# A change to a kernel

A Trainium2 kernel in Tile. Each change is traced through the code before it is run; then its result is given, and at the end why.

## The inputs

From the reference program:

~~~python
D_MODEL = 1024
BATCH = 1
SEQ = 1024
DEPTH = 1
DEC_BATCH = 8
DEC_SEQ = 8
PAST_LEN = 2048
PAGE_SIZE = 128
SSM_WIDTH = D_MODEL // 2
SSM_GROUP = 16
SSM_GROUPS = SSM_WIDTH // SSM_GROUP
SSM_STATE = 64
DT_MIN = 0.001
DT_MAX = 0.1
N_HEADS = 8
Q_LORA = 384
KV_LORA = 256
QK_NOPE = 64
QK_ROPE = 32
QK_HEAD = QK_NOPE + QK_ROPE
V_HEAD = 64
ROPE_THETA = 10000.0
ATTN_SCALE = QK_HEAD ** -0.5
Q_BLOCK = 128
D_FF = ((8 * D_MODEL // 3 + 255) // 256) * 256
PLE_DIM = 256
EPS = 1e-6
SPLIT_POINTS = (SSM_WIDTH,
                SSM_WIDTH + Q_LORA,
                SSM_WIDTH + Q_LORA + KV_LORA,
                SSM_WIDTH + Q_LORA + KV_LORA + QK_ROPE,
                SSM_WIDTH + Q_LORA + KV_LORA + QK_ROPE + D_MODEL)
D_IN = SPLIT_POINTS[-1] + D_MODEL
kernel_name = 'hybrid_s5_mla_decoder_step'
_first_inputs = setup_inputs
_narrow_inputs = setup_inputs
~~~

The reference program's inputs, by name, type and shape:

~~~text
x_prompt: float32 [1, 1024, 1024]
x_sample: float32 [8, 8, 1024]
p_prompt: float32 [1, 1, 1024, 256]
p_sample: float32 [1, 8, 8, 256]
cache_ckv: float32 [1, 160, 128, 256]
cache_kpe: float32 [1, 160, 128, 32]
state_ssm_re: float32 [1, 8, 32, 64]
state_ssm_im: float32 [1, 8, 32, 64]
page_table: int32 [8, 16]
norm_attn_g: float32 [1, 1024]
w_in: float32 [1, 1024, 3232]
q_norm_g: float32 [1, 384]
w_uq: float32 [1, 384, 8, 96]
kv_norm_g: float32 [1, 256]
w_uk: float32 [1, 256, 8, 64]
w_uv: float32 [1, 256, 8, 64]
q_norm_nope_g: float32 [1, 64]
q_norm_rope_g: float32 [1, 16]
k_norm_nope_g: float32 [1, 64]
k_norm_rope_g: float32 [1, 16]
ssm_lam_re: float32 [1, 32, 64]
ssm_lam_im: float32 [1, 32, 64]
ssm_log_dt: float32 [1, 32]
ssm_b_re: float32 [1, 32, 64, 16]
ssm_b_im: float32 [1, 32, 64, 16]
ssm_c_re: float32 [1, 32, 16, 64]
ssm_c_im: float32 [1, 32, 16, 64]
ssm_d: float32 [1, 512]
w_glu: float32 [1, 512, 512]
w_branch_a: float32 [1, 512, 1024]
w_branch_b: float32 [1, 512, 1024]
w_out: float32 [1, 1024, 1024]
norm_ffn_g: float32 [1, 1024]
w_gate: float32 [1, 1024, 2816]
w_up: float32 [1, 1024, 2816]
w_down: float32 [1, 2816, 1024]
norm_ple_g: float32 [1, 1024]
w_ple_gate: float32 [1, 1024, 1024]
w_ple: float32 [1, 256, 1024]
~~~

## The kernel

This version passes the check below. Parts that the changes do not touch are left out, as marked.

~~~python
import math
from collections import deque
from contextlib import ExitStack
import numpy as np
import concourse.bass as bass
import concourse.tile as tile
from concourse import mybir
from concourse._compat import with_exitstack
F32 = mybir.dt.float32
F32R = mybir.dt.float32r
I32 = mybir.dt.int32
AF = mybir.ActivationFunctionType
ALU = mybir.AluOpType
AX = mybir.AxisListType
PSUM = bass.MemoryType.PSUM
DRAM = bass.MemoryType.DRAM
SEQ = 1024
NB = 8
NQ = 8
NS = NB * NQ
NT = SEQ + NS
CH = ((0, 368), (368, 728), (728, 1088))
TOK = [128 * i for i in range(8)] + [NT - 128]
NTT = 9
NCHK = NT // 8
NPC = SEQ // 8
NH = 8
NPAGE = 16
NBLK = NPAGE + 1
REC = 672
FT = 22
FBLK = (4, 4, 4, 4, 3, 3)
EPS = 1e-6
SCALE = 96 ** -0.5
NEG = -1e30
MAGIC = 12582912.0
TWO_PI = 6.283185005187988
N_SLOTS = 38
WRB = 2
SW0 = 11
WT = (5, 1, 6, 4, 9, 3, 1, 17, 11)
PVLAG = 3
WQ0 = 7
WS = 1
KY = (1, 2, 1, 2)
VQ = 1
SY = (2, 1, 2, 5, 3, 2)
SQE = 1
DPW = (6, 8, 4)
ZPRE = 10
CY = (1.5,)
CW = (1, 1, 2, 4, 3, 2, 1, 2, 2, 2, 3)
QKLAG = 2
WC = (4.5, 0.5, 0, 1)
ULAG = 2
AY = (5, 1, 1)
PPS = 2
QKORD = (7, 6, 5, 4, 2, 3, 1, 0)
PTN = 4
NYP = (1, 2, 2)
ORD = 'stp'
PPG = 4
LY = (1,)
LV = 2
PSL = 2
PLD = 9
NLAG = 3
NRING = 4
NLD = 2
HT2 = NT // 2
HT4 = NT // 4
U_FF = 53
U_DN = U_FF + 2 * (FT - 1)
PROD = ((1, "a", 1), (2, "b", 1), (6, "a", 0), (7, "a", 0), (5, "c", 1), (3, "c", 0), (4, "a", 0))
class Arena:
    def __init__(self, pool, n):
        self.q = deque()
        self.total = 0
        self.tags = {}
        self.live = {}
        self.n = 0
        self.grow(pool, n)
    def get(self, shape, dt=F32, name="t"):
        if not self.q:
            raise RuntimeError("arena full: " + " ".join(sorted(self.live.values())))
        tag = self.q.popleft()
        self.n += 1
        nm = f"{name}_{self.n}"
        t = tag[0].tile(list(shape), dt, name=nm, tag=tag[1])
        self.tags[id(t)] = (tag, t)
        self.live[id(t)] = name
        return t
    def free(self, *ts):
        for t in ts:
            if isinstance(t, (list, tuple)):
                self.free(*t)
                continue
            tag, _ = self.tags.pop(id(t))
            del self.live[id(t)]
            self.q.append(tag)
    def grow(self, pool, n):
        for i in range(n):
            self.q.append((pool, f"s{self.total + i}"))
        self.total += n
def f(ap):
    return ap.bitcast(F32)
@with_exitstack
def body(ctx, tc, I, O):
    nc = tc.nc
    V, A, G, PE, SP = nc.vector, nc.scalar, nc.gpsimd, nc.tensor, nc.sync
    ctx.enter_context(tc.manual_schedule())
    cp = ctx.enter_context(tc.tile_pool(name="const", bufs=1))
    wp = ctx.enter_context(tc.tile_pool(name="wp", bufs=2))
    dr = ctx.enter_context(tc.tile_pool(name="dram", bufs=1, space=DRAM))
    cnt = [0]
    def T(pool, shape, dt=F32, name="c", tag=None, **k):
        cnt[0] += 1
        nm = f"{name}{cnt[0]}"
        return pool.tile(list(shape), dt, name=nm, tag=tag or nm, **k)
    cst = T(cp, list(I["cst"].shape), name="cst")
    col = 0
    def cslice(n):
        nonlocal col
        s = cst[:, col:col + n]
        col += n
        return s
# ... lines 127 to 147 left out
    NU = wsrc.shape[0]
    raws, his, los = {}, {}, {}
    nxt = {"load": 0, "split": 0, "blk": 0, "end": U_FF}
    def w_load():
        u = nxt["load"]
        if u < nxt["end"] and u < nxt["split"] + WRB:
            raws[u] = T(wp, [128, 8, 128], F32, "wr", tag="wr", bufs=WRB)
            SP.dma_start(raws[u], wsrc[u])
            nxt["load"] = u + 1
# ... lines 157 to 169 left out
    def w_block():
        b = nxt["blk"]
        nxt["blk"] = b + 1
        u, i = divmod(b, 8)
        if i == 0:
            while nxt["split"] <= min(u + 1, nxt["end"] - 1):
                w_split()
        return his[u][:, i, :], los[u][:, i, :]
    def w_unit():
        nxt["blk"] = -(-nxt["blk"] // 8) * 8
        w = w_block()
        u = nxt["blk"] // 8
        nxt["blk"] += 7
        return his[u].rearrange("p b c -> p (b c)"), los[u].rearrange("p b c -> p (b c)")
    side = []
    def spawn(gen, wait=0):
        side.append([gen, wait])
    def tick(n=1):
        for s in list(side):
            s[1] -= n
            if s[1] <= 0:
                try:
                    s[1] = next(s[0]) or 1
                except StopIteration:
                    side.remove(s)
    def drain():
        while side:
            tick(1000)
    sb = ctx.enter_context(tc.tile_pool(name="sb", bufs=1))
    S = Arena(sb, N_SLOTS)
    def split(hi, lo, x, g=None, leng=None):
        if g is None:
            A.activation(hi, x, AF.Copy)
            (leng or V).tensor_tensor(lo, x, f(hi), op=ALU.subtract)
        else:
            A.activation(hi, x, AF.Copy, scale=g)
            V.scalar_tensor_tensor(lo, x, g, f(hi), op0=ALU.mult, op1=ALU.subtract)
    def mm3(ps, xh, xl, first, last, w=None, chunks=CH, tk=True):
        wh, wl = w or w_block()
        for j, (a, b) in enumerate(((wh, xh), (wh, xl), (wl, xh))):
            for c, (c0, c1) in enumerate(chunks):
                PE.matmul(ps[c][:, :c1 - c0], a, b[:, c0:c1], start=first and j == 0, stop=last and j == 2)
        if tk:
            tick()
    def rsqrt(out, x, n, t1, t2):
        V.tensor_scalar(t1, x, 1.0 / n, EPS, op0=ALU.mult, op1=ALU.add)
        V.tensor_scalar(out.bitcast(I32), t1.bitcast(I32), -0.5, 1597463007.0, op0=ALU.mult, op1=ALU.add)
        for _ in range(3):
            V.tensor_tensor(t2, out, out, op=ALU.mult)
            V.scalar_tensor_tensor(t2, t2, -0.5, t1, op0=ALU.mult, op1=ALU.mult)
            V.scalar_tensor_tensor(out, t2, 1.5, out, op0=ALU.add, op1=ALU.mult)
    def small(shape, dt=F32):
        return T(cp, shape, dt, "sm", tag="sm%d" % int(np.prod(shape[1:])), bufs=2 if np.prod(shape[1:]) > 200 else 4)
    def token_sums(x, y=1):
        yield y
        p = m1()
        for t in range(NTT):
            PE.matmul(p[:, t * 2:t * 2 + 2], x[:, TOK[t]:TOK[t] + 128], ones[:, 0:2], start=True, stop=True)
        S.free(x)
        return p[:, :NTT * 2].rearrange("p (t n) -> p t n", n=2)
    def run(gen):
        try:
            while True:
                next(gen)
        except StopIteration as e:
            return e.value
    def row_bcast(psget, cols, out):
        for t0, t1 in ((0, 4), (4, 8), (8, 9)):
            p = psget()
            for t in range(t0, t1):
                PE.transpose(p[:, (t - t0) * 128:(t - t0 + 1) * 128], cols[:, t:t + 1].to_broadcast([128, 128]), ident)
            if t0 < 8:
                A.activation(out[:, t0 * 128:t1 * 128], p, AF.Copy)
            else:
                A.activation(out[:, 1024:1088], p[:, 64:128], AF.Copy)
    def stats(acc, n, out, rb, y=(1, 1, 2)):
        if len(acc) > 1:
            V.tensor_tensor(acc[0], acc[0], acc[1], op=ALU.add)
            S.free(acc[1])
        yield y[0]
        p = yield from token_sums(acc[0], y[1])
        rsqrt(out, p[:, :, 0], n, small([128, NTT]), small([128, NTT]))
        yield y[2]
        row_bcast(m1, out, rb)
    def sum_squares(k, x, acc):
        if k < 2:
            A.activation(acc[k], x, AF.Square)
        else:
            s = S.get([128, NT], name="sq")
            A.activation(s, x, AF.Square)
            V.tensor_tensor(acc[k % 2], acc[k % 2], s, op=ALU.add)
            S.free(s)
# ... lines 262 to 268 left out
    pM = ctx.enter_context(tc.tile_pool(name="psM", bufs=1, space=PSUM))
    psA = tc.tile_pool(name="psA", bufs=1, space=PSUM)
    pA = psA.__enter__()
    mi = [0]
    def d3():
        return [T(pA, [128, 512], F32, "d", tag="d", bufs=6) for _ in range(3)]
    def m1(tag=None):
        mi[0] += 1
        return T(pM, [128, 512], F32, "m", tag=tag or ("mA", "mB")[mi[0] % 2])
    onesr = T(cp, [128, 8], F32R, name="onesr")
    ind8r = T(cp, [128, 32], F32R, name="ind8r")
# ... lines 280 to 299 left out
    def u_raw(m):
        t = S.get([128, NT], name="ur")
        for c, (c0, c1) in enumerate(CH):
            A.activation(t[:, c0:c1], ps2[m][c][:, :c1 - c0], AF.Copy)
        uraw.append(t)
# ... lines 305 to 332 left out
    def mtile(evac):
        ps = d3()
        for k in range(8):
            mm3(ps, xh[k], xl[k], k == 0, k == 7)
        evac(ps)
    def ev_gate(m, dst):
        def ev(ps):
            t = S.get([128, NT], name="gt")
            for c, (c0, c1) in enumerate(CH):
                V.tensor_tensor(t[:, c0:c1], ps[c][:, :c1 - c0], Rb[:, c0:c1], op=ALU.mult)
            A.activation(t, t, AF.Sigmoid)
            G.dma_start(dst[m], t)
            S.free(t)
        return ev
    def u_store(m, src):
        t = S.get([128, 8, NCHK], name="u")
        for c, (c0, c1) in enumerate(CH):
            V.tensor_tensor(t[:, :, c0 // 8:c1 // 8].rearrange("p s j -> p j s"),
                            src[c].rearrange("p (j s) -> p j s", s=8),
                            Rb[:, c0:c1].rearrange("p (j s) -> p j s", s=8), op=ALU.mult)
        G.dma_start(uS[m].rearrange("p (s j) -> p s j", s=8), t)
        S.free(t)
    def ev_u(m):
        def ev(ps):
            if m == 2:
                for i in range(2):
                    u_store(i, [uraw[i][:, c0:c1] for c0, c1 in CH])
                    S.free(uraw[i])
            u_store(m, [ps[c][:, :c1 - c0] for c, (c0, c1) in enumerate(CH)])
        return ev
    Cab = S.get([128, 2, 32, 16], name="Cab")
    SP.dma_start(Cab, I["Cab"])
    SM = {}
    def ssm_tables():
# ... lines 367 to 369 left out
        def tiny(dt=F32):
            tn[0] += 1
            if dt is F32:
                return tp[(tn[0] - 1) // 32][:, (tn[0] - 1) % 32, :]
            return T(cp, [128, 32], dt, "tr")
        def tt(a, b, op, out=None):
            o = tiny() if out is None else out
            V.tensor_tensor(o, a, b, op=op)
            return o
        def frac(p):
            k = tiny()
            V.tensor_scalar(k, p, MAGIC, MAGIC, op0=ALU.add, op1=ALU.subtract)
            return tt(p, k, ALU.subtract)
        def fine_exp(out, x, sh):
            b = [S.get(sh, name="fe") for _ in range(4)]
            ki = S.get(sh, I32, name="fi")
            y, k, r, p = b
            V.tensor_scalar(y, x, -87.0, 88.0, op0=ALU.max, op1=ALU.min)
            V.tensor_scalar(k, y, 1.4426950408889634, MAGIC, op0=ALU.mult, op1=ALU.add)
            V.tensor_scalar(k, k, MAGIC, None, op0=ALU.subtract)
# ... lines 390 to 412 left out
        def ts(a, c):
            o = tiny()
            V.tensor_scalar(o, a, c, None, op0=ALU.mult)
            return o
# ... lines 417 to 422 left out
        V.tensor_scalar(t1h, tot, 3072.0, 3072.0, op0=ALU.add, op1=ALU.subtract)
# ... lines 424 to 431 left out
        def wrap():
            V.tensor_scalar(kk, ph, MAGIC, MAGIC, op0=ALU.add, op1=ALU.subtract)
            V.tensor_tensor(ph, ph, kk, op=ALU.subtract)
# ... lines 435 to 440 left out
        V.tensor_tensor(ph, ph, kk2, op=ALU.add)
# ... lines 442 to 444 left out
        V.tensor_scalar(ph2, ph, 0.25, None, op0=ALU.add)
        V.tensor_scalar(kk2, ph2, MAGIC, MAGIC, op0=ALU.add, op1=ALU.subtract)
        V.tensor_tensor(ph2, ph2, kk2, op=ALU.subtract)
# ... lines 448 to 462 left out
        V.tensor_scalar(Prs, Pr, sgn, None, op0=ALU.mult)
        V.tensor_scalar(Pin, Pi, -1.0, None, op0=ALU.mult)
        V.tensor_scalar(PiS, Pi, nsgn, None, op0=ALU.mult)
# ... lines 466 to 475 left out
        V.tensor_scalar(f2, fi, nsgn, None, op0=ALU.mult)
# ... lines 477 to 479 left out
        BB = S.get([128, 2, 32, 16], name="BB")
# ... lines 481 to 490 left out
    def ssm_block(q):
# ... lines 492 to 498 left out
        X = [S.get([128, 4, 9, 16], name="X") for _ in range(2)]
# ... lines 500 to 508 left out
        Y = S.get([128, 8, 8, 16], name="Y")
        Y2 = S.get([128, 8, 8, 16], name="Y2")
        by = [128, 8, 8, 16]
        V.tensor_tensor(Y, BB[:, 0, gs, None, :].to_broadcast(by), Pr[:, gs, 0:8, None].to_broadcast(by), op=ALU.mult)
        V.tensor_tensor(Y2, BB[:, 1, gs, None, :].to_broadcast(by), PiS[:, gs, 0:8, None].to_broadcast(by), op=ALU.mult)
        V.tensor_tensor(Y, Y, Y2, op=ALU.add)
# ... lines 515 to 518 left out
        for hf in range(2):
            kp = S.get([16, 4, 240], name="kp")
            G.memset(kp[:, :, 0:112], 0.0)
            p = m1()
            for i in range(4):
                g = 4 * hf + i
# ... lines 525 to 530 left out
            if WS & 1:
                yield 1
            p = m1()
            for i in range(4):
                PE.transpose(p[:, i * 128:(i + 1) * 128], Y[:, 4 * hf + i].rearrange("p s c -> p (s c)"), ident)
# ... lines 536 to 546 left out
        V.tensor_tensor(Tc, Ac, Bc, op=ALU.mult)
        V.tensor_tensor(t1, As, Bs, op=ALU.mult)
        V.tensor_tensor(Tc, Tc, t1, op=ALU.subtract)
        yield 1
        V.tensor_tensor(Ts, As, Bc, op=ALU.mult)
        V.tensor_tensor(t2, Ac, Bs, op=ALU.mult)
        V.tensor_tensor(Ts, Ts, t2, op=ALU.add)
# ... lines 554 to 558 left out
        for g in range(0, 8, 3):
            n = min(3, 8 - g)
            p = m1()
            for i in range(n):
                PE.matmul(p[:, i * NCHK:(i + 1) * NCHK], Mi[:, g + i, :], ug[:, g + i, :], start=True, stop=True)
# ... lines 564 to 570 left out
        def rot(src):
            V.tensor_tensor(f3(t1), src, f3(Tc), op=ALU.mult)
            V.tensor_tensor(f3(t2)[0:64], src[64:128], f3(Ts)[64:128], op=ALU.mult)
            V.tensor_tensor(f3(t2)[64:128], src[0:64], f3(Ts)[0:64], op=ALU.mult)
        rot(vp)
        V.tensor_tensor(t1, t1, t2, op=ALU.add)
# ... lines 577 to 592 left out
        V.tensor_tensor(e1, e1, e2, op=ALU.add)
# ... lines 594 to 597 left out
        for g in range(0, 8, 3):
            n = min(3, 8 - g)
            p = m1()
            for i in range(n):
                o = p[:, i * NCHK:(i + 1) * NCHK]
# ... lines 603 to 628 left out
    def ssm_all():
        yield from ssm_tables()
        for q in range(4):
            yield from ssm_block(q)
        S.free(SM["st"], SM["ct"], SM["pw"], SM["pw2"], SM["BB"], spA, Cab)
        SP.dma_start(O["ssm"], fin)
# ... lines 635 to 642 left out
    def ev_kv(ps):
        t = S.get([128, NT], name="kvr")
        for c, (c0, c1) in enumerate(CH):
            V.tensor_tensor(t[:, c0:c1], ps[c][:, :c1 - c0], Rb[:, c0:c1], op=ALU.mult)
        kvr.append(t)
    def ev_kr(ps):
        for j in range(2):
            t = S.get([48, NT], name="kpr")
            for c, (c0, c1) in enumerate(CH):
                V.tensor_tensor(t[:, c0:c1], ps[c][64 * j:64 * j + 48, :c1 - c0], Rb[64 * j:64 * j + 48, c0:c1],
                                op=ALU.mult)
            kpr.append(t)
# ... lines 655 to 673 left out
    def q_stats():
        pq = yield from token_sums(qacc[0], 3)
        r2 = small([128, NTT])
        V.tensor_tensor(r2, Rt, Rt, op=ALU.mult)
        V.tensor_tensor(r2, r2, pq[:, :, 0], op=ALU.mult)
        rsqrt(F1, r2, 384, small([128, NTT]), small([128, NTT]))
        V.tensor_tensor(F1, F1, Rt, op=ALU.mult)
        V.tensor_tensor(F2, F1, F1, op=ALU.mult)
# ... lines 682 to 686 left out
    def kv_latent():
# ... lines 688 to 694 left out
        for k in range(2):
# ... lines 696 to 704 left out
            yield 2
            pc = m1()
            PE.transpose(pc[:, 0:128], c[:, NT - 128:NT], ident)
            kc = slice(128 * k, 128 * k + 128)
# ... lines 709 to 713 left out
    KR = {}
# ... lines 715 to 721 left out
        V.tensor_tensor(r, x, cs[0], op=ALU.mult)
        G.tensor_tensor(sw, sw, cs[1], op=ALU.mult)
        yield 2
        V.tensor_tensor(r, r, sw, op=ALU.add)
# ... lines 726 to 759 left out
    def head_sums(sqs, out, y):
# ... lines 761 to 768 left out
        yield y
        p = m1()
        for t in range(NTT):
            PE.transpose(p[:, t * 8:(t + 1) * 8], row[:, TOK[t]:TOK[t] + 128], ident[0:8, 0:8])
# ... lines 773 to 777 left out
    def sq_split(x, ind):
        k = x.shape[0]
        hl = [S.get([k, NT], F32R, "sq") for _ in range(2)]
        split(hl[0], hl[1], x)
        S.free(x)
        sqs.extend((y, ind) for y in hl)
# ... lines 784 to 799 left out
    def k_rows():
        for t0 in (0, 4):
            p = m1()
            for t in range(4):
                PE.transpose(p[0:8, t * 128:(t + 1) * 128], rk[:, t0 + t, :], ident)
            cs = slice(t0 * 128, t0 * 128 + 512)
            split(rkr[0][:, cs], rkr[1][:, cs], p[0:8])
    def rk_rows(t0, hx):
        p = m1()
        for j in range(2):
            PE.matmul(p, hx, rkr[j][:, t0 * 128:t0 * 128 + 512], start=j == 0, stop=j == 1)
        return p
    def k_scale(m):
        for t0 in (0, 4):
            cs = slice(t0 * 128, t0 * 128 + 512)
            V.tensor_tensor(Kraw[m][:, cs], Kraw[m][:, cs], rk_rows(t0, hxr[:, 128 * m:128 * m + 128]), op=ALU.mult)
    def k_rope(r):
        x = S.get([128, SEQ], name="kr")
        for t0 in (0, 4):
            cs = slice(t0 * 128, t0 * 128 + 512)
            V.tensor_tensor(x[:, cs], kgt[:, cs], rk_rows(t0, hxr[:, 256 * r:256 * r + 256:2]), op=ALU.mult)
        yield 1
        h = S.get([128, SEQ], F32R, "krh")
        l = S.get([128, SEQ], F32R, "krl")
        split(h, l, x)
        for i, y in enumerate((h, l)):
            SP.dma_start(krS[i, r], f(y))
        S.free(x, h, l)
    Qraw = []
    HT = {}
# ... lines 830 to 837 left out
        V.scalar_tensor_tensor(Ql, q, g_qnope, f(Qh), op0=ALU.mult, op1=ALU.subtract)
# ... lines 839 to 843 left out
        (G if m else V).tensor_tensor(Kl, kk, f(Kh), op=ALU.subtract)
# ... lines 845 to 863 left out
    def k_side():
        yield from head_sums(sqs, ssk, KY[0])
        rsqrt(rk, ssk, 96, small([128, NTT, 8]), small([128, NTT, 8]))
        yield KY[1]
        k_rows()
# ... lines 869 to 878 left out
    def first_pair():
        while not Qraw or not {"qrope", "k0"} <= flags:
            yield 1
        yield from pair_prep(0)
        flags.add("prep")
# ... lines 884 to 925 left out
    V.tensor_tensor(ssq, ssq, F2[:, :, None].to_broadcast(b98), op=ALU.mult)
    rsqrt(rq, ssq, 96, small([128, NTT, 8]), small([128, NTT, 8]))
    V.scalar_tensor_tensor(rq, rq, SCALE, F1[:, :, None].to_broadcast(b98), op0=ALU.mult, op1=ALU.mult)
    nrq = T(cp, [128, NTT, 8], name="nrq")
    V.tensor_scalar(nrq, rq, -1.0, None, op0=ALU.mult)
    psA.__exit__(None, None, None)
    psC = tc.tile_pool(name="psC", bufs=1, space=PSUM, reuse_waits="tile")
# ... lines 933 to 935 left out
    def p_set(j):
        P = [S.get([128, 1024], name="P") for _ in range(4)]
        Pa.append(P)
        Pt.append([P[0][:, 0:128], P[1][:, 0:256], P[2][:, 0:384], Px[:, 512 * j:512 * j + 512], P[2][:, 384:1024],
                   P[1][:, 256:1024], P[0][:, 128:1024], P[3][:, 0:1024]])
    p_set(0)
    idr = T(cp, [128, 128], F32R, name="idr", tag="idr")
    A.activation(idr, ident, AF.Copy)
    cmr = T(cp, [128, 128], F32R, name="cmr", tag="cmr")
    A.activation(cmr, cmask, AF.Copy)
    Vt = []
    wuvh, wuvl = (w.rearrange("p (k c) -> p k c", k=2) for w in w_unit())
    def values(t):
        p = T(pC, [128, 512], F32, "PT", tag="PT", bufs=2)
        for k in range(2):
            for j, (a, b) in enumerate(((ch, wuvh), (ch, wuvl), (cl, wuvh))):
                PE.matmul(p, a[k][:, t * 128:(t + 1) * 128], b[:, k, :], start=k == 0 and j == 0, stop=k == 1 and j == 2)
        v = S.get([128, 8, 128], F32R, "V")
        Vt.append(v)
        yield
        pv = p.rearrange("p (h d) -> p h d", h=8)
        A.activation(v[:, :, 0:64], pv, AF.Copy)
        V.tensor_tensor(v[:, :, 64:128], pv, f(v)[:, :, 0:64], op=ALU.subtract)
    ptn = [0]
    def qk(h, i):
        Qh, Ql, Kh, Kl = HT[h]
        n = (i + 1) * 128
        s = T(pC, [128, 1024], F32, "S", tag="S", bufs=2)
        q0 = i * 128
        for c0 in range(0, n, 512):
            c1 = min(n, c0 + 512)
            for j, (a, b) in enumerate(((Qh, Kh), (Qh, Kl), (Ql, Kh))):
                PE.matmul(s[:, c0:c1], a[0:96, q0:q0 + 128], b[0:96, c0:c1], start=j == 0, stop=j == 2 and c1 < n)
        PE.matmul(s[:, q0:q0 + 128], idr, cmr, start=False, stop=True)
        sm = T(cp, [128, 4], F32, "sm4", tag="sm4", bufs=8)
        V.tensor_reduce(sm[:, 0:1], s[:, :n], axis=AX.X, op=ALU.max)
        V.tensor_tensor(sm[:, 1:2], sm[:, 0:1], nrq[:, i, h:h + 1], op=ALU.mult)
        for _ in range(QKLAG):
            yield
        P = Pt[h % 2][i]
        A.activation(P, s[:, :n], AF.Exp, bias=sm[:, 1:2], scale=rq[:, i, h:h + 1], accum_out=sm[:, 2:3])
        V.reciprocal(sm[:, 3:4], sm[:, 2:3])
        G.tensor_scalar(P, P, sm[:, 3:4], 1.0, op0=ALU.mult, op1=ALU.mult)
    outs = {}
    def pv(h, g, kt):
        last = 4 * g + 3
        if kt == 0:
            outs[g] = m1("mA" if g == 1 else "mB")
        o = outs[g]
        c0 = max(kt - 4 * g, 0) * 128
        if h == NH - 1 and kt % 2:
            p = T(pC, [128, 1024], F32, "S", tag="S", bufs=2)[:, 0:512]
        else:
            p = T(pC, [128, 512], F32, "PT", tag="PT", bufs=2)
        for i in range(max(kt, 4 * g), last + 1):
            j = (i - 4 * g) * 128
            PE.transpose(p[:, j:j + 128], Pt[h % 2][i][:, kt * 128:(kt + 1) * 128], ident)
        hl = ptb[ptn[0] % PTN]
        ptn[0] += 1
        split(hl[:, 0, c0:], hl[:, 1, c0:], p[:, c0:])
        for _ in range(PVLAG):
            yield
        for j in range(2):
            PE.matmul(o[:, c0:], Vt[kt][:, h, :], hl[:, j, c0:], start=kt == 0 and j == 0, stop=kt == last and j == 1)
        if kt == last:
            yield
            t = S.get([64, 2, 512], name="bo")
            A.activation(t[:, 0], o[64:128], AF.Copy)
            V.tensor_tensor(t[:, 1], o[0:64], t[:, 0], op=ALU.add)
            SP.dma_start(boS[h // 2][64 * (h % 2):64 * (h % 2) + 64, g * 512:(g + 1) * 512], t[:, 1])
            S.free(t)
    def window(h):
        qs_ = [(3 * n + WC[0], qk(h + 1, n)) for n in QKORD] if h + 1 < NH else []
        ps_ = []
        for g in (1, 0):
            for kt in range(4 * g + 4):
                ps_.append((1.7 * (4 - max(kt - 4 * g, 0)) + WC[1], g, kt))
        ps_ = [(c, pv(h, g, kt)) for c, g, kt in ps_] if h >= 0 else [(24, values(t)) for t in range(8)]
        qt, pt_ = sum(c for c, _ in qs_) or 1, sum(c for c, _ in ps_) or 1
        qd = pd = 0.0
        while qs_ or ps_:
            if h < 0:
                if "prep" not in flags and not ps_:
                    tick()
                    continue
                isq = qs_ and "prep" in flags and (not ps_ or len(qs_) * VQ >= len(ps_))
            else:
                isq = qs_ and (not ps_ or (qd + qs_[0][0] * WC[2]) / qt <= (pd + ps_[0][0] * WC[3]) / pt_)
            if isq:
                c, g = qs_.pop(0)
                qd += c
            else:
                c, g = ps_.pop(0)[0:2]
                pd += c
            next(g)
            step()
            active.append(g)
            tick()
    active = deque()
    def step():
        for _ in range(len(active)):
            x = active.popleft()
            if next(x, active) is not active:
                active.append(x)
    npool = I["recT"].shape[0] // 128
    recN, recT = (I[k].rearrange("(n p) r -> n p r", p=128) for k in ("recN", "recT"))
    pti = T(cp, [1, 128], I32, name="pti")
    SP.dma_start(pti, I["pt"])
    NP = NB * NPAGE
    rawT, rawN = {}, {}
    ldn = [0]
    def page_load(n):
        while ldn[0] < min(n, NP):
            p = ldn[0]
            ldn[0] += 1
            reg = SP.value_load(pti[0:1, p:p + 1], min_val=0, max_val=npool - 1)
            if p % 2 == 0:
                rawT[p // 2] = S.get([128, 2, 416], name="rawT")
            if p % 4 == 0:
                rawN[p // 4] = S.get([128, 4, 256], name="rawN")
            SP.dma_start(rawT[p // 2][:, p % 2], recT[bass.ds(reg, 1)].rearrange("o p r -> (o p) r"))
            SP.dma_start(rawN[p // 4][:, p % 4], recN[bass.ds(reg, 1)].rearrange("o p r -> (o p) r"))
    def d_prep():
        wuk = S.get([128, 2, 512], name="wuk")
        SP.dma_start(wuk, I["wuk"])
        wT = [S.get([64, 4, 256], name="wukT") for _ in range(2)]
        for i in range(2):
            SP.dma_start(wT[i], I["wukT"][:, 4 * i:4 * i + 4])
        page_load(4)
        knew = T(cp, [128, 128], F32R, name="knew")
        A.activation(knew, kst, AF.Copy)
        V.tensor_tensor(knew[64:128], kst[64:128], f(knew)[64:128], op=ALU.subtract)
        p = T(pC, [128, 1024], F32, "S", tag="S", bufs=2)[:, 0:512]
        for h in range(NH):
            PE.transpose(p[:, h * 64:(h + 1) * 64], rq[64:128, 8, h:h + 1].to_broadcast([64, 128]), ident[64:128, 64:128])
        V.scalar_tensor_tensor(qs, qs, g_k96, p[0:96].rearrange("p (h t) -> p h t", h=8), op0=ALU.mult, op1=ALU.mult)
        yield DPW[1]
        qtil = S.get([128, 2, NB, NH, NQ], name="qtil")
        p2 = T(pC, [128, 1024], F32, "S", tag="S", bufs=2)
        for k in range(2):
            p = p2[:, 512 * k:512 * k + 512]
            for h in range(NH):
                PE.matmul(p[:, h * 64:h * 64 + 64], wT[h // 4][:, h % 4, k * 128:(k + 1) * 128], qs[0:64, h, :],
                          start=True, stop=True)
            yield 1
        for k in range(2):
            p = p2[:, 512 * k:512 * k + 512]
            A.activation(qtil[:, k].rearrange("p b h q -> p h b q"), p.rearrange("p (h b q) -> p h b q", h=8, b=8), AF.Copy)
        S.free(wT)
        wuA = S.get([128, 2, 2, 256], F32R, name="wuA")
        split(wuA[:, :, 0], wuA[:, :, 1], wuk[:, :, 0:256])
        yield 1
        WB = [S.get([128, 2, 384], F32R, "WB") for _ in range(2)]
        for k in range(2):
            split(WB[k][:, 0, 64:320], WB[k][:, 1, 64:320], wuk[:, k, 256:512])
        S.free(wuk)
        yield 1
        qrf = S.get([32, NB, NH, NQ], name="qrf")
        G.tensor_copy(qrf.rearrange("p b h q -> p h b q"), qs[64:96].rearrange("p h (b q) -> p h b q", b=8))
        qrs = S.get([128, NB, 64], F32R, name="qrs")
        qf = qrf.rearrange("p b h q -> p b (h q)")
        G.tensor_copy(qrs[0:32], qf)
        G.tensor_tensor(qrs[32:64], qf, f(qrs)[0:32], op=ALU.subtract)
        G.tensor_copy(qrs[64:96], f(qrs)[0:32])
        G.tensor_copy(qrs[96:128], f(qrs)[32:64])
        S.free(qrf)
        DP.update(wuA=wuA, WB=WB, qtil=qtil, qrs=qrs, knew=knew)
        yield DPW[2]
        DP.update(olat=S.get([128, 2, NH, NB, NQ], name="olat"))
        page_load(8)
        for g in range(PSL):
            pair_split(g)
    ppn = []
    tts, kss_ = {}, {}
    st_ = {}
    DP = {}
    nat, fold2 = [], []
    def nat_ring():
        A.activation(cnat[:, 0, 256:258], ones[:, 0:2], AF.Copy)
        for _ in range(NRING):
            n = S.get([128, 2, 2, 258], F32R, "nat")
            nat.append(n)
            for i in range(2):
                A.activation(n[:, 0, i, 256:258], ones[:, 0:2], AF.Copy)
        fold2.append(T(cp, [128, 128], name='fold2', tag='kst'))
        for i in range(2):
            V.tensor_copy(fold2[0][:, 64 * i:64 * i + 64], fold)
    def chain(b, q=1):
        s, ms, kss, _ = st_.pop(b)
        r, t1, t2 = (T(cp, [128, NPAGE, 8], name="rs", tag="rs%d" % i) for i in range(3))
        V.tensor_tensor(ms, ms, kss[:, :, None].to_broadcast([128, NPAGE, 8]), op=ALU.add)
        V.tensor_scalar(t1, ms, 1.0 / 96, EPS, op0=ALU.mult, op1=ALU.add)
        V.tensor_scalar(r.bitcast(I32), t1.bitcast(I32), -0.5, 1597463007.0, op0=ALU.mult, op1=ALU.add)
        for i in range(3):
            if i:
                yield CW[i - 1] * q
            V.tensor_tensor(t2, r, r, op=ALU.mult)
            V.scalar_tensor_tensor(t2, t2, -0.5, t1, op0=ALU.mult, op1=ALU.mult)
            V.scalar_tensor_tensor(r, t2, 1.5, r, op0=ALU.add, op1=ALU.mult)
        sv = s[:, 0:NPAGE].rearrange("p b (h q) -> p (b h) q", h=8)
        V.tensor_tensor(sv, sv, r.rearrange("p b h -> p (b h)")[:, :, None].to_broadcast([128, NPAGE * 8, 8]), op=ALU.mult)
        yield CW[2] * q
        mx = small([128, 64])
        V.tensor_reduce(mx, s.rearrange("p b c -> p c b"), axis=AX.X, op=ALU.max)
        yield CW[3] * q
        p = m1("mA")
        PE.transpose(p[0:64, 0:128], mx, ident)
        m2 = small([64, 1])
        V.tensor_reduce(m2, p[0:64, 0:128], axis=AX.X, op=ALU.max)
        yield CW[4] * q
        p = m1("mA")
        PE.transpose(p[:, 0:64], m2.to_broadcast([64, 128]), ident[0:64, 0:64])
        V.tensor_tensor(s, s, p[:, None, 0:64].to_broadcast([128, NBLK, 64]), op=ALU.subtract)
        yield CW[5] * q
        A.activation(s, s, AF.Exp)
        yield CW[6]
        PP = []
        def weights(j):
            PP.append(S.get([128, 8, 128], F32R, "PP"))
            split(PP[j][:, :, 0:64], PP[j][:, :, 64:128], s[:, 8 * j:8 * j + 8], leng=G)
        weights(0)
        pn = ppn[b % 2]
        split(pn[:, 0:64], pn[:, 64:128], s[:, 16])
        yield CW[7]
        o = T(pD, [128, 512], F32, "c", tag="c", bufs=1) if b in (0, 2, 4) else m1("mB")
        def pv(i):
            if i < NPAGE:
                st, mv = PP[i // 8][:, i % 8], nat[(8 * b + i // 2) % NRING][:, :, i % 2]
            else:
                st, mv = pn, cnat
            for j in range(2):
                n = 258 - 2 * j
                PE.matmul(o[:, 0:n], st, mv[:, j, 0:n], start=i == 0 and j == 0, stop=i == NBLK - 1 and j == 1)
        for g in range(8 + NLAG):
            if g < 8:
                n = nat[(8 * b + g) % NRING]
                x = rawN[4 * b + g // 2][:, 2 * (g % 2):2 * (g % 2) + 2]
                split(n[:, 0, :, 0:256], n[:, 1, :, 0:256], x, leng=V if q > 1 and g % LV else G)
                if g % 2:
                    S.free(rawN.pop(4 * b + g // 2))
            if g == PPG:
                weights(1)
                S.free(s)
            if g >= NLAG:
                pv(2 * (g - NLAG))
                pv(2 * (g - NLAG) + 1)
                if g == NLAG + 3:
                    S.free(PP[0])
                if b == NB - 1 and g - NLAG >= 8 - NRING:
                    S.free(nat[(8 * b + g - NLAG) % NRING])
            yield LY[g % len(LY)] if q > 1 else NYP[g % len(NYP)]
        pv(NPAGE)
        S.free(PP[1])
        dn = small([128, 2])
        V.tensor_copy(dn, o[:, 256:258])
        yield CW[8]
        p = m1("mA")
        PE.matmul(p[:, 0:2], fold2[0], dn, start=True, stop=True)
        rs = small([128, 1])
        V.reciprocal(rs, p[:, 0:1])
        yield CW[9]
        ob = small([128, 256])
        A.activation(ob, o[:, 0:256], AF.Copy, scale=rs)
        yield CW[10]
        p = m1("mA")
        for k in range(2):
            PE.matmul(p[:, k * 64:(k + 1) * 64], ob[:, k * 128:(k + 1) * 128], fold, start=True, stop=True)
        A.activation(DP["olat"][:, :, :, b, :], p[:, 0:128].rearrange("p (k h q) -> p k h q", k=2, h=8), AF.Copy)
    def pair_split(g):
        if g >= NP // 2:
            return
        b, i = divmod(2 * g, NPAGE)
        ra = rawT.pop(g)
        t = S.get([128, 2, 2, 256], F32R, "T")
        split(t[:, 0], t[:, 1], ra[:, :, 0:256])
        if i == 0:
            s = S.get([128, NBLK, 64], name="s")
            sk = small([128, 64])
            SP.dma_start(sk, I["smask"][:, 64 * b:64 * b + 64])
            st_[b] = (s, T(cp, [128, NPAGE, 8], name="ms", tag="ms", bufs=2), small([128, NPAGE]), sk)
            cs = slice(320 * (b % 2), 320 * (b % 2) + 64)
            for k in range(2):
                w = DP["WB"][k]
                split(w[:, 0, cs], w[:, 1, cs], DP["qtil"][:, k, b].rearrange("p h q -> p (h q)"))
        if g % 2 == 0:
            kss_[g // 2] = S.get([128, 4, 128], F32R, "ks")
        ks, kr = kss_[g // 2][:, 2 * (g % 2):2 * (g % 2) + 2], ra[:, :, 288:416]
        A.activation(ks, kr, AF.Copy)
        V.tensor_tensor(ks[64:128], kr[64:128], f(ks)[64:128], op=ALU.subtract)
        kq = T(cp, [128, 2, 32], name="kq", tag="kq", bufs=2)
        for j in range(2):
            A.activation(kq[:, j], ra[:, j, 256:288], AF.Square, accum_out=st_[b][2][:, i + j:i + j + 1])
        S.free(ra)
        tts[g] = t
    for h in range(-1, NH):
        if h == NH - 2:
            spawn(d_prep(), DPW[0])
        if h == NH - 1:
            S.free(Pa[0])
        window(h)
        if h < 0:
            drain()
            S.free(ch, cl)
            p_set(1)
            ptb.extend(S.get([128, 2, 512], F32R, "pt") for _ in range(PTN))
        if h + 1 < NH:
            S.free(HT[h + 1])
        if h < 5 and h % 2:
            spawn(pair_prep((h + 1) // 2 + 1), 1)
    while active:
        step()
    drain()
    S.free(Vt, Pa[1], Px, ptb)
    psC.__exit__(None, None, None)
    psD = tc.tile_pool(name="psD", bufs=1, space=PSUM, reuse_waits="tile")
    pD = psD.__enter__()
    def score(b, th, tl, kk, pa=None):
        p = T(pD, [128, 512], F32, "b", tag="b", bufs=3)
        wc = slice(64 * (b % 2), 64 * (b % 2) + 320)
        wq = slice(320 * (b % 2), 320 * (b % 2) + 64)
        qc = slice(256 * (b % 2), 256 * (b % 2) + 64)
        for k in range(2):
            for j, (a, w) in enumerate(((th, 0), (th, 1), (tl, 0))):
                first = k == 0 and j == 0
                st = a[:, k * 128:(k + 1) * 128]
                if pa is not None:
                    PE.matmul(pa, st, wuA[:, k, w], start=first, stop=k == 1 and j == 2)
                    PE.matmul(p[:, 0:320], st, WB[k][:, w, wc], start=first, stop=False)
                else:
                    PE.matmul(p[:, qc], st, WB[k][:, w, wq], start=first, stop=False)
        PE.matmul(p[:, qc], kk, qrs[:, b], start=False, stop=True)
        return p[:, qc], p[:, 64 - 64 * (b % 2):320 - 64 * (b % 2)]
    pas = {}
    def page(n):
        b, i = divmod(n, NPAGE)
        s, ms, _, sk = st_[b]
        t, ks = tts[n // 2], kss_[n // 4]
        if n % 2 == 0:
            pas[0] = T(pD, [128, 512], F32, "a", tag="a", bufs=2)
        pa = pas[0][:, 256 * (n % 2):256 * (n % 2) + 256]
        pq, pk = score(b, t[:, 0, i % 2], t[:, 1, i % 2], ks[:, i % 4], pa)
        if i % 2 == 1:
            S.free(tts.pop(n // 2))
        if i % 4 == 3:
            S.free(kss_.pop(n // 4))
        yield
        sq = sqb[n % 4]
        A.activation(sq[:, 0], pa, AF.Square)
        A.activation(sq[:, 1], pk, AF.Square)
        V.tensor_reduce(ms[:, i], sq.rearrange("p a (h d) -> p (a h) d", d=64), axis=AX.X, op=ALU.add)
        A.activation(s[:, i], pq, AF.Copy)
        if i == NPAGE - 1:
            pq, _ = score(b, cnew[:, 0].rearrange("p k t -> p (k t)"), cnew[:, 1].rearrange("p k t -> p (k t)"), knew)
            sv = s[:, 16].rearrange("p (h q) -> p h q", h=8)
            V.tensor_tensor(sv, pq.rearrange("p (h q) -> p h q", h=8),
                            rk[:, 8, :, None].to_broadcast([128, 8, 8]), op=ALU.mult)
            V.tensor_tensor(s[:, 16], s[:, 16], sk, op=ALU.add)
            spawn(chain(b) if b < NB - 1 else last_chain(), 1)
    zh, zl, bh, bl = [], [], [], []
    def load_split(src, hs, ls, n, nk=4):
        xs = []
        for k in range(nk):
            xs.append(S.get([128, NT], name="x"))
            SP.dma_start(xs[k], src[k])
        yield n
        for k in range(nk):
            hs.append(S.get([128, NT], F32R, "h"))
            ls.append(S.get([128, NT], F32R, "l"))
            split(hs[k], ls[k], xs[k])
            S.free(xs[k])
            yield 1
    peS = T(dr, [8, 128, NT], name="peS")
    def last_chain():
        yield from chain(NB - 1, CY[0])
        yield from d_end()
    def d_end():
        olat = DP["olat"]
        wuv = S.get([128, 2, 512], name="wuv")
        SP.dma_start(wuv, I["wuv"])
        yield 3
        p = m1()
        for h in range(NH):
            for k in range(2):
                PE.matmul(p[0:64, h * 64:(h + 1) * 64], wuv[:, k, h * 64:(h + 1) * 64],
                          olat[:, k, h].rearrange("p b q -> p (b q)"), start=k == 0, stop=k == 1)
        bos = S.get([64, 512], name="bos")
        A.activation(bos, p[0:64], AF.Copy)
        for h in range(NH):
            SP.dma_start(bx[h // 2][64 * (h % 2):64 * (h % 2) + 64, SEQ:NT], bos[:, h * 64:(h + 1) * 64])
        S.free(bos, wuv, olat)
        yield 3
        for k in range(4):
            split(bh[k][:, SEQ:NT], bl[k][:, SEQ:NT], bx[k][:, SEQ:NT])
        S.free(bx)
    bx = []
    def b_load():
        for k in range(4):
            bx.append(S.get([128, NT], name="x"))
            SP.dma_start(bx[k][:, 0:SEQ], boS[k][:, 0:SEQ])
        yield 6
        for k in range(4):
            bh.append(S.get([128, NT], F32R, "h"))
            bl.append(S.get([128, NT], F32R, "l"))
            split(bh[k][:, 0:SEQ], bl[k][:, 0:SEQ], bx[k][:, 0:SEQ])
            yield 2
    ppn.extend(T(cp, [128, 128], F32R, name="ppn", tag=t) for t in ("idr", "cmr"))
    wuA, WB, qrs, knew = (DP[k] for k in ("wuA", "WB", "qrs", "knew"))
    sqt = [S.get([128, 2, 2, 256], name="sqd") for _ in range(2)]
    nat_ring()
    sqb = [x[:, i] for x in sqt for i in range(2)]
    for n in range(NP):
        page_load(n + PLD)
        g = page(n)
        next(g)
        for o in ORD:
            if o == "p" and n % 2 == 0 or o == "P" and n % 2 == 1:
                pair_split(n // 2 + PSL)
            if o == "s":
                step()
            if o == "t":
                tick()
        active.append(g)
        if n == NP - ZPRE:
            spawn(load_split(zS, zh, zl, 2), 1)
    step()
    S.free(sqt, wuA, WB, DP["qtil"], qrs)
    spawn(b_load(), 14)
    psD.__exit__(None, None, None)
    psE = tc.tile_pool(name="psE", bufs=1, space=PSUM, reuse_waits="tile")
    pA = psE.__enter__()
    ah, al = [], []
    for m in range(4):
        z = S.get([128, NT], name="z")
        SP.dma_start(z, zS[m])
        ps = d3()
        for k in range(4):
            mm3(ps, zh[k], zl[k], k == 0, k == 3)
        s = S.get([128, NT], name="s")
        h = S.get([128, NT], F32R, "ah")
        l = S.get([128, NT], F32R, "al")
        for c, (c0, c1) in enumerate(CH):
            A.activation(s[:, c0:c1], ps[c][:, :c1 - c0], AF.Sigmoid)
        V.tensor_tensor(s, s, z, op=ALU.mult)
        split(h, l, s)
        ah.append(h)
        al.append(l)
        S.free(s, z)
    S.free(zh, zl)
    def branch(m, xh_, xl_, gsrc, ps=None):
        gate = S.get([128, NT], name="gate")
        SP.dma_start(gate, gsrc[m])
        if ps is None:
            ps = d3()
            for k in range(4):
                mm3(ps, xh_[k], xl_[k], k == 0, k == 3)
        for c, (c0, c1) in enumerate(CH):
            V.tensor_tensor(gate[:, c0:c1], ps[c][:, :c1 - c0], gate[:, c0:c1], op=ALU.mult)
        return gate
    two = [d3(), d3()]
    ws = [w_block() for _ in range(8)]
    for k, m in [(k, m) for m in range(2) for k in range(3)] + [(3, 0), (3, 1)]:
        mm3(two[m], ah[k], al[k], k == 0, k == 3, w=ws[4 * m + k])
    for m in range(8):
        t = branch(m, ah, al, gaS, two[m] if m < 2 else None)
        G.dma_start(maS[m], t)
# ... lines 1401 to 1408 left out
        V.tensor_tensor(t, t, ma, op=ALU.add)
# ... lines 1410 to 1419 left out
    def sumsq(k, x, e):
        if k < 2:
            a = S.get([128, NT], name="acc")
            A.activation(a, x, AF.Square)
            acc.append(a)
        else:
            s = S.get([128, NT], name="sq")
            A.activation(s, x, AF.Square)
            a = acc[k % 2 if len(acc) > 1 else 0]
            e.tensor_tensor(a, a, s, op=ALU.add)
            S.free(s)
# ... lines 1431 to 1455 left out
    def x_load(n):
        for _ in range(n):
            xr.append(S.get([128, NT], name="x"))
            SP.dma_start(xr[-1], xS[len(xr) - 1])
# ... lines 1460 to 1467 left out
    def first_mm():
        ps = d3()
        for k in range(8):
            mm3(ps, uh[k], ul[k], k == 0, k == 7)
        return ps
    def first_scaled(ps, t):
        for c, (c0, c1) in enumerate(CH):
            V.tensor_tensor(t[:, c0:c1], ps[c][:, :c1 - c0], Rb[:, c0:c1], op=ALU.mult)
    def first_norm(m):
        V.scalar_tensor_tensor(xr[m], xr[m], g_ffn[:, m:m + 1], Rb, op0=ALU.mult, op1=ALU.mult)
# ... lines 1478 to 1489 left out
    V.tensor_tensor(gt_, gt_, ut_, op=ALU.mult)
# ... lines 1491 to 1494 left out
    def ff_load(t, what="gu"):
        if t < FT:
            if "g" in what:
                rg[t] = T(wp, [128, 8, 128], F32, "rg", tag="wr", bufs=WRB)
                SP.dma_start(rg[t], wsrc[U_FF + 2 * t - 2])
            if "u" in what:
                ru[t] = T(wp, [128, 8, 128], F32, "ru", tag="wh")
                SP.dma_start(ru[t], wsrc[U_FF + 2 * t - 1])
# ... lines 1503 to 1507 left out
        def put(i, x):
            w = W[t, i] = S.get([128, 2, 4, 128], F32R, "w")
            split(w[:, 0], w[:, 1], x)
# ... lines 1511 to 1521 left out
        V.tensor_tensor(a21, a11, a21, op=ALU.subtract)
# ... lines 1523 to 1538 left out
        def hi(i, x):
            o = S.get([128, 2, HT2], F32R, "o")
            A.activation(o[:, 0], x, AF.Copy)
            ops[i].append(o)
        def lo(i, p, x):
            o = ops[i][p]
            V.tensor_tensor(o[:, 1], x, f(o)[:, 0], op=ALU.subtract)
# ... lines 1546 to 1582 left out
    def upto(gen, i):
        while next(gen) != i:
            pass
# ... lines 1586 to 1614 left out
    def h_load(d):
        ts = range(f0s[d], f0s[d] + FBLK[d])
        x = [S.get([128, NT], name="hx") for _ in ts]
        for i, t in enumerate(ts):
            SP.dma_start(x[i], hS[t])
        yield 6
        for i, t in enumerate(ts):
            hh[t] = S.get([128, NT], F32R, "hh")
            hl[t] = S.get([128, NT], F32R, "hl")
            split(hh[t], hl[t], x[i])
            S.free(x[i])
            yield 2
    for t in range(1, FT):
# ... lines 1628 to 1632 left out
        P = S.get([128, 2, HT2], name="P")
# ... lines 1634 to 1667 left out
            def prepare():
                if start:
                    if n < 3:
                        next(wts)
                        upto(toks, PROD[n + 4][0])
                    for _ in range((0, 0, 0, 2, 1, 1, 2)[n]):
                        next(wnext, 0)
                elif n == 0:
                    next(wts, 0)
                else:
                    next(wnext, 0)
# ... lines 1679 to 1708 left out
    def norm_in(k, x, g):
        h = S.get([128, NT], F32R, "xh")
        l = S.get([128, NT], F32R, "xl")
        split(h, l, x, g[:, k:k + 1])
        xh.append(h)
        xl.append(l)
        sumsq(k, x, V if k > 5 else G)
# ... lines 1716 to 1736 left out
    def pe_load():
        if len(pe) < 8:
            t = S.get([128, NT], name="pe")
            SP.dma_start(t, peS[len(pe)])
            pe.append(t)
    def gate_mm(m):
        ps = d3()
        for k in range(8):
            mm3(ps, xh[k], xl[k], k == 0, k == 7)
        return ps
# ... lines 1747 to 1768 left out
def _consts():
# ... lines 1770 to 1789 left out
    cols.append(np.tile(j[None], (128, 1)))
# ... lines 1791 to 1796 left out
    pos = np.concatenate([np.arange(SEQ), np.tile(2048 + np.arange(NQ), NB)]).astype(np.float32)
    inv = np.float32(10000.0) ** (-np.arange(16, dtype=np.float32) / np.float32(16))
    ang = (pos[:, None] * inv[None, :]).astype(np.float64)
    cos = np.tile(np.cos(ang).T, (8, 1)).astype(np.float32)
    sin = np.tile(np.sin(ang).T, (8, 1)).astype(np.float32)
    hexp = (np.arange(8)[:, None] == np.arange(512)[None] // 64).astype(np.float32)
    return cst, np.stack([cos, sin]), m.reshape(128, -1).astype(np.float32), hexp
def _blocks(w, ncols=128):
    k, m = w.shape
    return w.reshape(k // 128, 128, m // 128, 128).transpose(2, 0, 1, 3).reshape(-1, 128, 128)
def _pack(i):
# ... lines 1808 to 1850 left out
    cols.append(np.tile(qr_g, 8)[:, None])
    cols.append(np.tile(kr_g, 8)[:, None])
    cols.append(np.tile(g("q_norm_nope_g"), 2)[:, None])
    cols.append(np.tile(g("k_norm_nope_g"), 2)[:, None])
# ... lines 1855 to 1858 left out
    ld = np.tile(g("ssm_log_dt")[None, :], (128, 1))
# ... lines 1860 to 1871 left out
    kT = np.tile(kp.transpose(0, 2, 1), (1, 4, 1))
# ... lines 1873 to 1875 left out
_DRAM_OUTS = {"y": (8, 128, NT), "ckv": (2, 128, NT), "kpe": (2, 16, NT), "ssm": (128, 32, 9)}
def kernel(**inputs):
# ... lines 1878 to 1881 left out
    for name, a in _pack(inputs).items():
        arrays[f"in_{name}_dram"] = a
        ins[name] = nc.dram_tensor(f"in_{name}_dram", a.shape, mybir.dt.from_np(a.dtype), kind="ExternalInput").ap()
    for name, shape in _DRAM_OUTS.items():
        outs[name] = nc.dram_tensor(f"out_{name}_dram", shape, F32, kind="ExternalOutput").ap()
# ... lines 1887 to 1901 left out
~~~

## The check

Each version is built for the chip and then run in the instruction-level simulator with its race detector on. The run must end, and the outputs must be finite and agree with the reference within bounds. A version can fail by a data race, a semaphore race, a deadlock, NaN or inf, wrong values, a read of memory that it has not written, or a refusal by the build. The simulator fills memory that was never written with NaN and refuses most reads of bytes that still belong to an earlier tile. Tile gives a tile its slot at its first write; tiles of one tag take their slots in the order in which the code first writes them, while other ready work may be reordered; a deadlock over slots is found when the kernel is built.

## Change 1, to the kernel above

~~~diff
--- before.py
+++ after.py
@@ -1136,7 +1136,11 @@
         V.tensor_tensor(sv, sv, r.rearrange("p b h -> p (b h)")[:, :, None].to_broadcast([128, NPAGE * 8, 8]), op=ALU.mult)
         yield CW[2] * q
         mx = small([128, 64])
-        V.tensor_reduce(mx, s.rearrange("p b c -> p c b"), axis=AX.X, op=ALU.max)
+        mx1 = small([128, 64])
+        V.tensor_reduce(mx1, s[:, 8:NBLK].rearrange("p b c -> p c b"), axis=AX.X, op=ALU.max)
+        yield q
+        V.tensor_reduce(mx, s[:, 0:8].rearrange("p b c -> p c b"), axis=AX.X, op=ALU.max)
+        V.tensor_tensor(mx, mx, mx1, op=ALU.max)
         yield CW[3] * q
         p = m1("mA")
         PE.transpose(p[0:64, 0:128], mx, ident)
@@ -1189,7 +1193,7 @@
         dn = small([128, 2])
         V.tensor_copy(dn, o[:, 256:258])
         yield CW[8]
-        p = m1("mA")
+        p = o[:, 384:512] if b < 5 else m1("mA")
         PE.matmul(p[:, 0:2], fold2[0], dn, start=True, stop=True)
         rs = small([128, 1])
         V.reciprocal(rs, p[:, 0:1])
@@ -1197,7 +1201,8 @@
         ob = small([128, 256])
         A.activation(ob, o[:, 0:256], AF.Copy, scale=rs)
         yield CW[10]
-        p = m1("mA")
+        if b >= 5:
+            p = m1("mA")
         for k in range(2):
             PE.matmul(p[:, k * 64:(k + 1) * 64], ob[:, k * 128:(k + 1) * 128], fold, start=True, stop=True)
         A.activation(DP["olat"][:, :, :, b, :], p[:, 0:128].rearrange("p (k h q) -> p k h q", k=2, h=8), AF.Copy)
~~~

### Trace

1. Hunk by hunk.
 - Hunk 1: one max reduce over 17 blocks of `s` becomes two, over blocks 8:17 into `mx1` and 0:8 into `mx`, with `yield q` between and a max merge. Touches tag `sm64` (4 bufs) and the chain's timing.
 - Hunk 2: `p` becomes `o[:, 384:512]` for b < 5, inside the bank of `o` (tag `c` for b 0, 2, 4; `mB` for b 1, 3).
 - Hunk 3: for b < 5 the fold output reuses that `p`; for b >= 5 `m1("mA")` stays.

2. Do the reduces cover all blocks? 8:17 and 0:8 make 17, `NBLK`. `mx1` is written first, `mx` second, then merged in place on VectorE from partition-0 SBUF operands. Block 16 was written before the chain was spawned. Nothing alters `s` between the reduces: the subtraction comes after both.

3. Can `sm64` lock up? Visible users are `sk`, `mx1` and `mx`. `sk(b+1)` is written at iteration 16b+12; `mx1` and `mx` of chain b-1 fall at 16b+4 and 16b+5, and are consumed by 16b+9. Live together: `sk(b)`, `mx1`, `mx`, at most one more `sk`: four. No cycle; the tag exists, so no new space.

4. Does a start=True matmul in the bank damage `o`? Columns 0:258 hold results; `p` is 384:512, each partition 512 fp32. The Trainium skill's PSUM page says first_mm clears written bits over the whole bank, not data. `pv(NPAGE)` has ended the group before `dn` is copied, so no later accumulation needs those bits. `ob` still reads intact `o[:, 0:256]`. The final matmuls write 384:448 and 448:512, each start=True, and both survive.

5. Is there a bank collision? The order is dn copy (VectorE), fold2 matmul needing `dn`, reciprocal needing `p`, `ob` on ScalarE needing `rs`, fold matmul needing `ob`, olat copy needing that. Each link is a data dependency, so no two engines meet in the bank; Tile tracks the same tile throughout.

6. Does the longer life of `o` collide with the next user? One tick per page. Chain b starts at T0 = 16(b+1). Formerly g=0 fell at T0+16, now T0+17; the first pv, at g=3, is T0+22; olat is T0+42. Tag `c`: b=0 ends at 58, b=2 first writes at 48+22 = 70. `mB`: b=3 ends at 106, b=5 first writes at 118. From 5 to 6 only 16 ticks separate them, but b=5 keeps `mA`: its `o` ends at T0+39 while o6 starts at T0+38, the same relation as before since both shift by one. PE blocks there until `ob` of 5, which depends only on matmuls already issued; no cycle. Chain 7 is slower still.

7. Does the parity of `mi` change? Ten calls to `m1` vanish (two for each of b 0 to 4), an even number, so later untagged calls alternate as before.

8. Does the delay fill the arena of 38? Seen fixed: qtil, qrs, wuA, olat, 2 WB, 2 sqt, 4 nat = 12. Steady peak at phase 0 in `pair_split`: rawT 3, tts 3, kss 2, rawN 11, PP 2, s 3 = 24, so 36 in both versions. Tail with `load_split`: at n=120, rawT 2, tts 3, kss 2, rawN 10, PP 2, s 2, x 4 = 25, so 37; formerly 36. At n=122, rawT 1, tts 2, kss 2, rawN 9, PP 2, s 2, z 7 = 25, again 37. One slot remains. Whether unseen code holds two others is not printed; this stays the open risk.

9. Does the last chain finish in time? With q=1.5 the new yield takes two ticks, moving the `bh` tail split from about tick 49 to 51 after the loop; the gate work gives 48 ticks. The old version also overran, so something among the left-out lines 1401 to 1408 must finish it; those lines are not visible. Rings `nat` and `ppn` shift equally in chains 0 to 6, and chain 7 only moves later.

10. Weighing: coverage, bank content and ordering hold. The riskiest new access is the fold2 matmul into the bank of `o`; it is closed by `pv(NPAGE)` ending accumulation and by `dn` and `ob` ordering the rest. Remaining doubt is the arena's last slot and the hidden hand-over. A pass is forecast.

Verdict before the run: it passes the check (chance of passing: 77 in 100).

### Result

The version passed the check.

## Why change 1 passed

A near version deadlocked:

~~~text
DeadlockException: Deadlock detected!
Tile wr975_11357 (needed by I-11358, InstDMACopy from kernel.py::155) is waiting for a slot of tag 'wr' of pool 'wp' (bufs=2); all of that tag's slots are held by wr330_4073, wr957_11193.
Tile m961_11230 (needed by I-11312, InstMatmult from kernel.py::1172) is waiting for a slot of tag 'mB' of pool 'psM' (bufs=1); all of that tag's slots are held by m916_10690.
If the tiles on a line above must be live at the same time, raise bufs= for their tag or give some of them another tag.
  line 1890, in kernel: with tile.TileContext(nc) as tc:
~~~

From that version to this one:

~~~diff
--- before.py
+++ after.py
@@ -1194,5 +1194,5 @@
         V.tensor_copy(dn, o[:, 256:258])
         yield CW[8]
-        p = o[:, 384:512]
+        p = o[:, 384:512] if b < 5 else m1("mA")
         PE.matmul(p[:, 0:2], fold2[0], dn, start=True, stop=True)
         rs = small([128, 1])
@@ -1202,4 +1202,6 @@
         A.activation(ob, o[:, 0:256], AF.Copy, scale=rs)
         yield CW[10]
+        if b >= 5:
+            p = m1("mA")
         for k in range(2):
             PE.matmul(p[:, k * 64:(k + 1) * 64], ob[:, k * 128:(k + 1) * 128], fold, start=True, stop=True)
~~~

The place most easily broken is the shared slot `mB` between chains 5 and 6: `o` goes to tag `c` only for `b in (0, 2, 4)`, so both use `mB`, which has bufs=1.

With `T0` as the tick on which chain 5 starts, its `fold2` matmul falls at T0+37, `ob` at T0+39 and the fold matmul at T0+42. Chain 6 starts 16 ticks later and first writes its `o` at T0+38.

In the near version `p = o[:, 384:512]` held for every b, so chain 5's `o` was still needed by the fold matmul. That matmul stands on TensorE's queue behind chain 6's first `pv` matmul, which was waiting for the slot. The message shows the wait, not the queue order: m961, needed by an InstMatmult at line 1172, which by the hunk headers is the matmul inside `pv`, waits for `mB` held by m916. These are likely the `o` of chains 6 and 5; the message gives no chain numbers. The stalled `wr` load is likely a consequence.

Here `if b >= 5: p = m1("mA")` makes `ob` the last use of `o`. It runs on ScalarE and needs from TensorE only matmuls issued before T0+38, the last of them `fold2`, so the slot is freed. For b < 5 there is room: chain 3 ends at 106, chain 5 first writes at 118.

The rule is a slot kept until its tile's last use, while under `tc.manual_schedule()` TensorE's matmuls keep program order.

The trace in hindsight. Step 6 decided it: it found the 5-to-6 overlap at T0+39 against T0+38 and why `ob` breaks the cycle. Its ticks recount, as do the ten removed `m1` calls of step 7, the 36 and 37 slots of step 8, and 49, 51 and 48 in step 9. Steps 8 and 9 leaned on left-out lines: whether unseen code holds more arena slots, and what finishes the last chain. The pass shows that the arena did not run out and that the last chain finished in time in this build; it does not show which lines finish it. It settles nothing about the chip.

To carry over. When a change lets a one-slot PSUM tile serve as scratch for later matmuls, find the tick of its last matmul and compare it with the next same-tag tile's first matmul on TensorE's queue, chain by chain.
